# A change to a kernel

A Trainium2 kernel in Tile. Each change is traced through the code before it is run; then its result is given, and at the end why.

## The inputs

From the reference program:

~~~python
D_MODEL = 2048
BATCH = 1
SEQ = 256
DEPTH = 1
MLA_HEADS = 16
MLA_Q_RANK = 512
MLA_KV_RANK = 512
MLA_NOPE = 128
MLA_ROPE = 64
MLA_V = 128
MLA_QK_DIM = MLA_NOPE + MLA_ROPE
ROPE_THETA = 10000.0
FOX_HEADS = 16
FOX_HEAD_DIM = 128
FOX_FORGET_BIAS = 2.0
MLA_WIDTH = MLA_HEADS * MLA_V
FOX_WIDTH = FOX_HEADS * FOX_HEAD_DIM
MIX_WIDTH = MLA_WIDTH + FOX_WIDTH
Q_BLOCK = 128
PEER_HEADS = 8
PEER_QUERY_DIM = 256
PEER_HALF = PEER_QUERY_DIM // 2
PEER_N_KEYS = 128
PEER_N_EXPERTS = PEER_N_KEYS * PEER_N_KEYS
PEER_TOPK = 16
PEER_BLOCK = 128
NORM_EPS = 1e-6
IN_SPLIT_SIZES = (MLA_Q_RANK, MLA_KV_RANK, MLA_ROPE,
                  FOX_WIDTH, FOX_WIDTH, FOX_WIDTH, FOX_HEADS,
                  MLA_WIDTH, FOX_WIDTH)
IN_WIDTH = sum(IN_SPLIT_SIZES)
IN_SPLIT_POINTS = tuple(sum(IN_SPLIT_SIZES[:i + 1]) for i in range(len(IN_SPLIT_SIZES) - 1))
DEPTH_2 = 2
D_MIX = D_MODEL
A_HEADS = 4
A_HEAD_DIM = 128
A_QK_HALF = A_HEAD_DIM // 2
D_A = A_HEADS * A_HEAD_DIM
def setup_inputs(seed=0):
    out = dict(first_inputs(seed))
    for name, value in second_inputs(seed + 1).items():
        if name != "x":
            out[name + "_2"] = value
    return out
def setup_inputs(seed=0):
    import zlib
    import numpy as np
    out = dict(_drawn_inputs(seed))
    spreads = {}
    factors = {'mix_norm_g': 3.51,
     'b_gate': 6.904,
     'mla_q_latent_g': 7.251,
     'mla_kv_latent_g': 6.288,
     'mla_q_norm_g': 7.778,
     'mla_k_norm_g': 7.678,
     'fox_q_norm_g': 5.106,
     'fox_k_norm_g': 5.751,
     'diff_lambda_2': 6.771,
     'diff_head_gain_2': 30.409,
     'conv_b_2': 8.0,
     'conv_ln_g_2': 31.742,
     'conv_ln_b_2': 28.775}
    for name, (base, spread) in spreads.items():
        noise = np.random.default_rng([zlib.crc32(name.encode()), seed]).standard_normal(out[name].shape)
        drawn = base * np.exp(spread * noise) if base else spread * noise
        out[name] = __import__('jax').numpy.asarray(drawn.astype(out[name].dtype))
    for name, factor in factors.items():
        out[name] = (out[name] * factor).astype(out[name].dtype)
    return out
~~~

## The kernel

This version passes the check below. Parts that the changes do not touch are left out, as marked.

~~~python
import math
from contextlib import ExitStack
import numpy as np
import concourse.bass as bass
import concourse.tile as tile
from concourse import mybir
from concourse._compat import with_exitstack
F32 = mybir.dt.float32
F32R = mybir.dt.float32r
BF16 = mybir.dt.bfloat16
I32 = mybir.dt.int32
U32 = mybir.dt.uint32
AF = mybir.ActivationFunctionType
OP = mybir.AluOpType
AX = mybir.AxisListType
P, T, D, TB = 128, 256, 2048, 2
# ... lines 17 to 30 left out
class Task:
    def __init__(self, gen, after, at, apart, lane):
        self.gen, self.after, self.apart, self.lane = gen, [a for a in after if a is not None], apart, lane
        self.due = self.end = at + apart
        self.done = self.started = False
class Tasks:
    def __init__(self, apart, most):
        self.queue, self.apart, self.most, self.tick = [], apart, most, 0
        self.gap, self.free = [0, 0, 0, 0], [0, 0, 0, 0]
    def add(self, gen, after=(), apart=None, lane=0):
        t = Task(gen, list(after), self.tick, self.apart if apart is None else apart, lane)
        self.queue.append(t)
        return t
    def ready(self, t):
        return all(a.done and self.tick >= a.end for a in t.after) and self.tick >= t.due
    def step(self):
        self.tick += 1
        for lane in range(4):
            if self.tick < self.free[lane]:
                continue
            running = sum(t.started for t in self.queue if t.lane == lane)
            for t in self.queue:
                if t.lane != lane or (not t.started and running >= self.most) or not self.ready(t):
                    continue
                t.started = True
                self.free[lane] = max(self.free[lane], self.tick - 1) + self.gap[lane]
                wait = next(t.gen, END)
                if wait is END:
                    t.done, t.end = True, self.tick + t.apart
                    self.queue.remove(t)
                else:
                    t.due = max(t.due, self.tick - 1) + (t.apart if wait is None else wait)
                break
    def flush(self, tasks):
        for t in tasks:
            while not t.done:
                self.step()
# ... lines 68 to 82 stand in the diff
    sidep = ctx.enter_context(tc.tile_pool(name="sidep", bufs=4, space=bass.MemoryType.PSUM))
    dram = ctx.enter_context(tc.tile_pool(name="dram", bufs=1, space=bass.MemoryType.DRAM))
    ctx.enter_context(tc.manual_schedule())
    count = [0]
    def nm(s):
        count[0] += 1
        return f"{s}_{count[0]}"
    def s4(shape, dt=F32):
        return s4p.tile([P] + shape, dt, tag="s4", name=nm("s4"))
    def s2(shape, dt=F32):
        return s2p.tile([P] + shape, dt, tag="s2", name=nm("s2"))
    def small(n):
        t = smp.tile([P, 32], F32, tag="sm", name=nm("sm"))
        return t[:, 0:n]
    def kept(shape, dt=F32, name="kept", p=P):
        if name in SHARED:
            return const.tile([p] + shape, dt, name=nm(name), tag=SHARED[name], bufs=2)
# ... lines 100 to 106 left out
    X = res.tile([P, TB, D], F32, name="X")
    ident = kept([128], name="ident")
    A.dma_start(out=ident, in_=a["cst"][:, 0:128])
    warm = s2([512], BF16)
    V.memset(warm, 0.0)
    A.activation(out=small(1), in_=warm[:, 0:1], func=AF.Square)
# ... lines 113 to 117 left out
    A.dma_start(out=vec[:, 0:VEC["cb"]], in_=a["vec"][:, 0:VEC["cb"]])
# ... lines 119 to 121 left out
        A.dma_start(out=causal[:, c0:c0 + 128], in_=a["cst"][:, 128:256])
    halves = kept([2], name="halves")
    V.tensor_reduce(out=halves, in_=ident.rearrange("p (a b) -> p a b", a=2), axis=AX.X, op=OP.add)
    def vcol(name, i=0):
        return vec[:, VEC[name] + i:VEC[name] + i + 1]
    def copy_scaled(dst, src, scale):
        A.activation(out=dst, in_=src, func=AF.Copy, scale=scale)
    def rsqrt(src, n, scale, eps, post=1.0, between=()):
        between = list(between)
        v, y, b = small(n), small(n), small(n)
        V.tensor_scalar(out=v, in0=src, scalar1=scale, scalar2=eps, op0=OP.mult, op1=OP.add)
# ... lines 133 to 142 left out
        if post != 1.0:
            V.tensor_scalar(out=y, in0=y, scalar1=post, scalar2=None, op0=OP.mult)
        return y
    def split(hi, lo, src):
        A.copy(out=hi, in_=src)
        V.tensor_tensor(out=lo, in0=src, in1=hi.bitcast(F32), op=OP.subtract)
    def split_scaled(hi, lo, src, scale):
        A.activation(out=hi, in_=src, func=AF.Copy, scale=scale)
        V.scalar_tensor_tensor(out=lo, in0=src, scalar=scale, in1=hi.bitcast(F32), op0=OP.mult, op1=OP.subtract)
    def split_rows(hi, lo, src, gain, k):
        for i in range(2):
            A.activation(out=hi[:, i, :], in_=src[:, i, :], func=AF.Copy, scale=vcol(gain, k + i))
# ... lines 155 to 157 left out
    def transposed(src_of, n):
        for c in range(0, n, 2):
            pt = side()
            pv = pt.rearrange("p (c t) -> p c t", c=2)
            for i in range(min(2, n - c)):
                for tb in range(TB):
                    PE.transpose(pv[:, i, tb * P:(tb + 1) * P], src_of(c + i, tb), ident)
            yield pv, c
    XT = {}
    def new_xt():
        XT["h"] = res.tile([P, 16, T], F32R, tag="xh", name=nm("xh"))
        XT["l"] = res.tile([P, 16, T], F32R, tag="xl", name=nm("xl"))
    def xt_chunk(kg, gain):
        xh, xl = XT["h"], XT["l"]
        for pv, c in transposed(lambda c, tb: X[:, tb, (kg * 4 + c) * P:(kg * 4 + c + 1) * P], 4):
            k = kg * 4 + c
            if gain is None:
                split(xh[:, k:k + 2, :], xl[:, k:k + 2, :], pv)
            else:
                split_rows(xh[:, k:k + 2, :], xl[:, k:k + 2, :], pv, gain, k)
    tasks = Tasks(4, 4)
    jobs = []
    def passes(ps, lh, ll, kc, wh, wl, start, stop, tbs, low=None):
        for tb in tbs:
            t = slice(tb * P, (tb + 1) * P)
            if low is not True:
                PE.matmul(ps[tb], lhsT=lh[:, kc, t], rhs=wh, start=start, stop=False)
                PE.matmul(ps[tb], lhsT=lh[:, kc, t], rhs=wl, start=False, stop=False)
            if low is not False:
                PE.matmul(ps[tb], lhsT=ll[:, kc, t], rhs=wh, start=False, stop=stop)
    def block_jobs(srcs, post, get=None, pre=None, need=None, mid=None, first_by_token=False, by_token=False,
# ... lines 189 to 191 left out
        for kg, src in enumerate(srcs):
            def mm(c, wh, wl, tbs, low=None, kg=kg):
                lh, ll = own(kg) if own else get() if get else (XT["h"], XT["l"])
                if kg == 0 and c == 0 and tbs[0] == 0 and not low:
                    st["ps"] = [acc(), acc()]
                kc = kg * 4 + c
                passes(st["ps"], lh, ll, c if own else kc, wh, wl, kc == 0, kc == 4 * n - 1, tbs, low)
            def at_end(*tb):
                post(st["ps"], *tb)
            jobs.append(Job(src, mm, pre=(lambda *tb, kg=kg: pre(kg, *tb)) if pre else None,
                            post=at_end if kg == n - 1 else None, need=need if kg == 0 else None,
                            mid=(lambda kg=kg: mid(kg)) if mid else None,
                            by_token=by_token or (first_by_token and kg == 0)))
    def add_jobs(srcs, get, need, first=None, after=None, last_by_token=False):
        for n, src in enumerate(srcs):
            def post(ps, *tbs, n=n):
                c = slice(n * 512, (n + 1) * 512)
                for tb in tbs or range(TB):
                    if first is None:
                        V.tensor_tensor(out=X[:, tb, c], in0=X[:, tb, c], in1=ps[tb], op=OP.add)
                    else:
                        V.scalar_tensor_tensor(out=X[:, tb, c], in0=X[:, tb, c], scalar=first, in1=ps[tb],
                                               op0=OP.mult, op1=OP.add)
                if after:
                    after(n, *tbs)
            block_jobs([src], post, get=get, need=need, by_token=last_by_token and n == len(srcs) - 1)
    S = {}
# ... lines 219 to 225 left out
    def start_sums(kg):
        junk = s2([512])
        for tb in range(TB):
            A.activation(out=junk, in_=X[:, tb, kg * 512:(kg + 1) * 512], func=AF.Square,
                         accum_out=S["xss"][:, 4 * tb + kg:4 * tb + kg + 1])
    def start_norm():
        rx = kept([TB], name="rx")
        tot = small(2)
        V.tensor_reduce(out=tot, in_=S["xss"].rearrange("p (b i) -> p b i", b=TB), axis=AX.X, op=OP.add)
# ... lines 235 to 238 left out
    def latent_post(name, gain):
        def post(ps):
            raw = s4([TB, 512])
            sq = s4([TB, 512])
            ss = small(2)
            for tb in range(TB):
                copy_scaled(raw[:, tb], ps[tb], rx(tb))
                A.activation(out=sq[:, tb], in_=ps[tb], func=AF.Square, scale=rx(tb), accum_out=ss[:, tb:tb + 1])
            r = kept([TB], name="rl")
            V.tensor_copy(out=r, in_=rsqrt(ss, 2, 1.0 / 512, 1e-6))
            S[name + "_r"] = r
            h, l = s4([4, T], F32R), s4([4, T], F32R)
            S[name] = (h, l)
            def work():
                for pv, c in transposed(lambda c, tb: raw[:, tb, c * P:(c + 1) * P], 4):
                    split_rows(h[:, c:c + 2, :], l[:, c:c + 2, :], pv, gain, c)
                yield END
            S[name + "_t"] = tasks.add(work())
        return post
    def rope_tables():
        posi = kept([TB], I32, "posi")
        G.dma_start(out=posi, in_=a["pos"])
        fr = s2([32])
        G.dma_start(out=fr, in_=row_bcast(a["freq"], 0, 32))
        gains = s2([2, 64])
        G.dma_start(out=gains.rearrange("p a b -> p (a b)"), in_=row_bcast(a["ropeg"], 0, 128))
# ... lines 265 to 280 left out
        A.activation(out=c, in_=r, func=AF.Sin, scale=0.5)
        A.activation(out=r, in_=r, func=AF.Sin)
# ... lines 283 to 304 left out
    def small_job():
        st = {}
        def mm(part, wh, wl, tbs):
            if part == 0:
                st["ps"] = acc()[0:80, 0:T]
            ps = st["ps"]
            for c in range(4):
                kc = part * 4 + c
                h, l = wh[:, c * 80:(c + 1) * 80], wl[:, c * 80:(c + 1) * 80]
                PE.matmul(ps, lhsT=h, rhs=XT["h"][:, kc, :], start=kc == 0, stop=False)
                PE.matmul(ps, lhsT=h, rhs=XT["l"][:, kc, :], start=False, stop=False)
                PE.matmul(ps, lhsT=l, rhs=XT["h"][:, kc, :], start=False, stop=kc == 15)
        def post():
            kT = s2([T])
            A.copy(out=kT[0:80, :], in_=st["ps"])
            kp = kept([TB, 80], name="kp")
            def work():
                pt = side()
                for tb in range(TB):
                    PE.transpose(pt[:, tb * 80:(tb + 1) * 80], kT[0:80, tb * P:(tb + 1) * P], ident[0:80, 0:80])
                for tb in range(TB):
                    copy_scaled(kp[:, tb], pt[:, tb * 80:(tb + 1) * 80], rx(tb))
                yield END
            t = tasks.add(work())
            S["key_t"] = tasks.add(key_work(kp), [S["rope_t"], t])
            S["forget_t"] = tasks.add(forget_work(kp), [t])
        jobs.append(Job(a["wsm"], mm, post=post, cols=1280))
    def key_work(kp):
# ... lines 333 to 335 left out
        V.tensor_reduce(out=ssk, in_=sq, axis=AX.X, op=OP.add)
# ... lines 337 to 340 left out
    def forget_work(kp):
        bf = s2([16])
        G.dma_start(out=bf, in_=row_bcast(a["bforget"], 0, 16))
        tri = s4([TB, T])
        G.dma_start(out=tri.rearrange("p b t -> p (b t)"), in_=a["cst"][:, 256:768])
        z, u, lf = s2([TB, 16]), s2([TB, 16]), s2([TB, 16])
        S["fd"] = dram.tile([16, T], F32, name="fd")
        yield
        V.tensor_tensor(out=z, in0=kp[:, :, 64:80], in1=bf[:, None, :].to_broadcast([P, TB, 16]), op=OP.add)
        A.activation(out=u, in_=z, func=AF.Abs)
        A.activation(out=u, in_=u, func=AF.Exp, scale=-1.0)
        A.activation(out=u, in_=u, func=AF.Ln, bias=1.0)
        V.scalar_tensor_tensor(out=lf, in0=z, scalar=0.0, in1=u, op0=OP.min, op1=OP.subtract)
        yield
        pf = side()[0:16, 0:T]
        for tb in range(TB):
            PE.matmul(pf, lhsT=lf[:, tb], rhs=tri[:, tb, :], start=tb == 0, stop=tb == TB - 1)
        F = s2([T])
        A.activation(out=F[0:16], in_=pf, func=AF.Copy, scale=-1.0)
        G.dma_start(out=S["fd"], in_=F[0:16])
        yield END
    def forget_bias(g):
        f, f0 = s4([4, T]), s2([4, P])
        G.dma_start(out=f.rearrange("p h t -> p (h t)"), in_=row_bcast(S["fd"], 4 * g * T, 4 * T))
# ... lines 365 to 367 left out
        V.tensor_tensor(out=f[:, :, P:T], in0=f[:, :, P:T], in1=mask, op=OP.add)
        S["fbias", g] = (f0, f)
        yield END
    def raw_of(ps, scales=None):
        raw = s4([TB, 512])
        for tb in range(TB):
            if scales is None:
# ... lines 375 to 378 left out
    def head_sums(raw, nh, w):
        sq = s4([TB, nh, w])
        rv = raw.rearrange("p b (h d) -> p b h d", h=nh)
        A.activation(out=sq, in_=rv, func=AF.Square)
        ss = small(TB * nh)
        V.tensor_reduce(out=ss, in_=sq.rearrange("p b h d -> p (b h) d"), axis=AX.X, op=OP.add)
        return ss
    def scale_heads(raw, r, nh, w):
        rv = raw.rearrange("p b (h d) -> p b h d", h=nh)
        V.tensor_tensor(out=rv, in0=rv,
                        in1=r.rearrange("p (b h) -> p b h", b=TB)[:, :, :, None].to_broadcast([P, TB, nh, w]),
                        op=OP.mult)
    def exchange(src):
        gt = s4([TB, 4, 4, 32])
        mem = dram.tile([P, TB, 4, P], F32, name=nm("xm"))
        for tb in range(TB):
            V.transpose(out=gt[:, tb].rearrange("p q b c -> p b q c"), in_=src[:, tb])
        G.dma_start(out=mem, in_=gt.rearrange("p t q b c -> p t q (b c)"))
# ... lines 397 to 403 stand in the diff
    def to_heads(raw, *gains):
        back = yield from exchange(raw)
        dsts = [s4([4, T]) for _ in gains]
        for dst, gain in zip(dsts, gains):
            copy_scaled(by_32(dst), back, gain)
        return dsts if len(dsts) > 1 else dsts[0]
    def fox_norm(key, raw, gain, post):
        def work():
            ss = head_sums(raw, 4, P)
            yield
            r = rsqrt(ss, 8, 1.0 / P, 1e-6, post)
            scale_heads(raw, r, 4, P)
            yield
            S[key] = yield from to_heads(raw, gain)
            yield END
        return work()
    def softmax_block(sc, b0, b1, sums):
        pr = s2([384])
        mx, nmax = small(2), small(2)
        parts = ((slice(0, 128), b0), (slice(128, 384), b1))
        for i, (c, bias) in enumerate(parts):
            V.tensor_tensor_reduce(out=pr[:, c], in0=sc[:, c], in1=bias, scale=1.0, scalar=-3.0e38, op0=OP.add,
                                   op1=OP.max, accum_out=mx[:, i:i + 1])
        V.tensor_scalar(out=nmax, in0=mx, scalar1=-1.0, scalar2=None, op0=OP.mult)
        for i, (c, bias) in enumerate(parts):
# ... lines 429 to 445 left out
    def attention(parts, b0, b1, v, y, h):
        sc = side()
        qk(sc, parts)
# ... lines 449 to 455 left out
        for tb in range(TB):
# ... lines 457 to 459 left out
    def qk(sc, parts):
        for q0, k1, o0 in ((0, P, 0), (P, T, P)):
            for i, (q, k) in enumerate(parts):
                PE.matmul(sc[:, o0:o0 + k1], lhsT=q[:, q0:q0 + P], rhs=k[:, 0:k1], start=i == 0,
                          stop=i == len(parts) - 1)
    def fox_group(g):
# ... lines 466 to 473 left out
        def post_v(ps):
            v = raw_of(ps, rx)
            y = s4([TB, 512])
            S["yf", g] = y
            S["yf_t", g] = []
            def head(h):
                qT, kT = S["fq", g], S["fk", g]
                f0, f = S["fbias", g]
                yield from attention([(qT[:, h], kT[:, h])], f0[:, h], f[:, h], v, y, h)
# ... lines 483 to 488 left out
    def rope_q_jobs():
        ssr = kept([TB, 16], name="ssr")
        for b in range(2):
            def post(ps, b=b):
                r = S["cq_r"]
                raw = raw_of(ps, lambda tb: r[:, tb:tb + 1])
                def work():
                    sq = s4([TB, 8, 64])
                    rv = raw.rearrange("p b (h d) -> p b h d", h=8)
                    A.activation(out=sq, in_=rv, func=AF.Square)
                    V.tensor_reduce(out=ssr[:, :, 8 * b:8 * b + 8], in_=sq, axis=AX.X, op=OP.add)
                    yield
                    dst = s4([TB, 8, 64])
                    rotate(dst, rv, 0, 8)
                    S["qrot", b] = dst
                    S["ssr"] = ssr
                    yield END
                S["qrot_t", b] = tasks.add(work(), [S["rope_t"]])
            block_jobs([a["wqr"][b]], post, get=lambda: S["cq"], need=lambda: [S["cq_t"]])
    def mla_group(g):
        keys = {}
        def rope_T(src, apart):
            dst = s4([2, 2, T]) if apart else s2([2, T])
            sv = src.rearrange("p b h d -> p b (h d)")
            for pv, c in transposed(lambda c, tb: sv[:, tb, c * P:(c + 1) * P], 2):
                if not apart:
                    A.copy(out=dst, in_=pv)
                for i in range(2 if apart else 0):
                    copy_scaled(dst[:, :, i], pv, halves[:, i:i + 1])
            return dst
        def post_q(ps):
            r = S["cq_r"]
            raw = raw_of(ps, lambda tb: r[:, tb:tb + 1])
            def work():
                ss = head_sums(raw, 4, P)
                yield
                ssv = ss.rearrange("p (b h) -> p b h", b=TB)
                V.tensor_tensor(out=ssv, in0=ssv, in1=S["ssr"][:, :, 4 * g:4 * g + 4], op=OP.add)
                r = rsqrt(ss, 8, 1.0 / 192, 1e-6, 192 ** -0.5)
                scale_heads(raw, r, 4, P)
                qr = s2([TB, 4, 64])
                V.tensor_tensor(out=qr, in0=S["qrot", g // 2][:, :, 4 * (g % 2):4 * (g % 2) + 4, :],
                                in1=r.rearrange("p (b h) -> p b h", b=TB)[:, :, :, None].to_broadcast([P, TB, 4, 64]),
                                op=OP.mult)
                yield 9
                qr = rope_T(qr, False)
                S["mq", g] = ((yield from to_heads(raw, vcol("mq"))), qr)
                yield END
            keys["q"] = tasks.add(work(), [S["qrot_t", g // 2]])
        def post_k(ps):
            r = S["ckv_r"]
            raw = raw_of(ps, lambda tb: r[:, tb:tb + 1])
            def work():
                ss = head_sums(raw, 4, P)
                yield
                ssv = ss.rearrange("p (b h) -> p b h", b=TB)
                V.tensor_tensor(out=ssv, in0=ssv, in1=S["ssk"][:, :, None].to_broadcast([P, TB, 4]), op=OP.add)
                r = rsqrt(ss, 8, 1.0 / 192, 1e-6)
                scale_heads(raw, r, 4, P)
                kr = s2([TB, 4, 64])
                V.tensor_tensor(out=kr, in0=S["kr"].to_broadcast([P, TB, 4, 64]),
                                in1=r.rearrange("p (b h) -> p b h", b=TB)[:, :, :, None].to_broadcast([P, TB, 4, 64]),
                                op=OP.mult)
                yield 9
                kr = rope_T(kr, True)
                S["mk", g] = ((yield from to_heads(raw, vcol("mk"))), kr)
                yield END
            keys["k"] = tasks.add(work(), [S["key_t"]])
        def post_v(ps):
            r = S["ckv_r"]
            v = raw_of(ps, lambda tb: r[:, tb:tb + 1])
            y = s4([TB, 512])
            S["ym", g] = y
            S["ym_t", g] = []
            def head(h):
                (qT, qr), (kT, kr) = S["mq", g], S["mk", g]
                parts = [(qT[:, h], kT[:, h]), (qr[:, h // 2], kr[:, h // 2, h % 2])]
                yield from attention(parts, causal[:, 0:128], causal[:, 128:384], v, y, h)
            for h in range(4):
                S["ym_t", g].append(tasks.add(head(h), [keys["q"], keys["k"]]))
        block_jobs([a["wqn"][g]], post_q, get=lambda: S["cq"], need=lambda: [S["cq_t"]])
# ... lines 570 to 586 stand in the diff
        def pre(kg):
            if kg == 0:
                st["b"] = s2([512])
                G.dma_start(out=st["b"], in_=row_bcast(a["bgate"], (b - 14) * 512, 512))
        def post(ps):
            z = s4([TB, 512])
            for tb in range(TB):
                V.scalar_tensor_tensor(out=z[:, tb], in0=ps[tb], scalar=rx(tb), in1=st["b"], op0=OP.mult, op1=OP.add)
            A.activation(out=z, in_=z, func=AF.Tanh, scale=0.5)
            tasks.flush(S["y" + kind + "_t", g])
            y = S["y" + kind, g]
            V.scalar_tensor_tensor(out=z, in0=z, scalar=1.0, in1=y, op0=OP.add, op1=OP.mult)
            merged_task(("m" + kind, g), z)
        block_jobs([a["win"][b, k] for k in range(4)], post, pre=pre)
    def out_jobs(kind, g, after=None):
        key = ("m" + kind, g)
        kg = g + (4 if kind == "f" else 0)
        add_jobs([a["wout"][kg, n] for n in range(4)], lambda: S[key], lambda: [S[key + ("t",)]], after=after)
# ... lines 605 to 631 left out
    jobs[-4].pre = lambda: S.update(clear_t=tasks.add(clear_tables(), apart=8, lane=1))
# ... lines 633 to 639 left out
    def ffn_chunk(n):
# ... lines 641 to 645 left out
        for tb in range(TB):
            A.activation(out=sq, in_=X[:, tb, n * 512:(n + 1) * 512], func=AF.Square,
                         accum_out=S["fss"][:, tb, n:n + 1])
        def work():
            xt_chunk(n, "ffn")
            if n == 3:
                rf = kept([TB], name="rf")
                tot = small(TB)
                V.tensor_reduce(out=tot, in_=S["fss"], axis=AX.X, op=OP.add)
                V.tensor_copy(out=rf, in_=rsqrt(tot, 2, 1.0 / D, 1e-6))
                S["rf"] = rf
            yield END
        S["chunk_t"][n] = tasks.add(work(), apart=3, lane=1)
# ... lines 659 to 664 left out
    def keys_load():
        kk = [s4([8, 128]) for _ in range(2)]
        for i in range(2):
            G.dma_start(out=kk[i].rearrange("p a b -> p (a b)"), in_=a["keys"][:, i * 1024:(i + 1) * 1024])
# ... lines 669 to 676 left out
    def peer_q_jobs():
# ... lines 678 to 682 left out
        for b in range(4):
            def post(ps, b=b):
                raw = raw_of(ps, rf)
                sc = s4([TB, 4, 128])
                def work():
                    qT = s4([4, T])
                    for pv, c in transposed(lambda c, tb: raw[:, tb, c * P:(c + 1) * P], 4):
                        A.copy(out=qT[:, c:c + 2, :], in_=pv)
                    yield
                    kk = S["keys"][b // 2]
                    for tb in range(TB):
                        pt = side()
                        for c in range(4):
                            PE.matmul(pt[:, c * P:(c + 1) * P], lhsT=qT[:, c, tb * P:(tb + 1) * P],
                                      rhs=kk[:, 4 * (b % 2) + c, :], start=True, stop=True)
                        A.copy(out=sc[:, tb], in_=pt.rearrange("p (c n) -> p c n", c=4))
                    yield END
                t = tasks.add(work(), apart=3)
# ... lines 701 to 720 left out
            block_jobs([a["wpq"][b, k] for k in range(4)], post, pre=peer_pace if b == 0 else None)
    def route(tb, b):
# ... lines 723 to 731 left out
        A.activation(out=gate, in_=gate, func=AF.Exp)
# ... lines 733 to 736 left out
        V.tensor_reduce(out=sm, in_=gate, axis=AX.X, op=OP.add)
        V.reciprocal(out=rs, in_=sm)
        V.tensor_tensor(out=gate, in0=gate, in1=rs[:, :, None].to_broadcast([P, 2, 16]), op=OP.mult)
        for i in range(2):
# ... lines 741 to 744 left out
            V.tensor_reduce(out=ie[:, i], in_=eq, axis=AX.X, op=OP.add)
            yield
        V.scalar_tensor_tensor(out=abf[:, 0], in0=ie[:, 0], scalar=32.0,
                               in1=S["lane"][:, None, :].to_broadcast([P, 2, 16]), op0=OP.mult, op1=OP.add)
# ... lines 749 to 756 left out
    def scatter(b):
        for h in (2 * b, 2 * b + 1):
            for k in range(8):
                for q, gd in enumerate(S["gd"]):
                    pick = S["pick"][q // 2][:, q % 2]
                    G.indirect_dma_start(
# ... lines 763 to 767 left out
    def clear_tables():
        S["gd"] = [dram.tile([P, 2, P * 32], F32, name=f"gd{q}") for q in range(T // QT)]
# ... lines 770 to 775 left out
    def expert_in_jobs(g):
        def post(ps):
            ga = s4([TB, 512])
            for tb in range(TB):
                A.activation(out=ga[:, tb], in_=ps[tb], func=AF.Gelu, scale=rf(tb))
            gt = s4([TB, 4, 4, 32])
            S["ad", g] = dram.tile([P, TB, 4, P], F32, name=f"ad{g}")
            def work():
                for tb in range(TB):
                    V.transpose(out=gt[:, tb].rearrange("p q b c -> p b q c"), in_=ga[:, tb])
                    yield
                G.dma_start(out=S["ad", g], in_=gt.rearrange("p t q b c -> p t q (b c)"))
                yield END
            tasks.add(work(), (), 1)
        block_jobs([a["ut"][g, k] for k in range(4)], post)
    def weights_load(g):
        tasks.flush(S["gates_t"])
        aT, gg = s4([TB, 4, 4 * 32]), s4([T // QT, 2, 4 * 32])
        for q in range(4):
            G.dma_start(out=aT[32 * q:32 * q + 32],
                        in_=S["ad", g][:, :, q].rearrange("(i r) t x -> r t i x", i=4))
        for q, gd in enumerate(S["gd"]):
            G.dma_start(out=gg[:, q], in_=gd[:, :, g * 4 * 32:(g + 1) * 4 * 32])
        S["loaded", g] = (aT, gg)
    def weigh(g):
        def work():
            aT, gg = S["loaded", g]
            h, l = s4([4, T], F32R), s4([4, T], F32R)
            av = aT.rearrange("p t i x -> p (t i x)")
            V.tensor_tensor(out=av, in0=av, in1=gg.rearrange("p q i x -> p (q i x)"), op=OP.mult)
            hv, lv = (x.rearrange("p b (g c) -> p g b c", c=32) for x in (h, l))
            split(hv, lv, aT.rearrange("p t i (b c) -> p (t i) b c", b=4))
            S["W", g] = (h, l)
            yield END
        S["W_t", g] = tasks.add(work(), (), 1, 1)
    def expert_out_jobs(pair, after=None):
        gs = (2 * pair, 2 * pair + 1)
        n0 = len(jobs)
        for n in range(4):
            def post(ps, n=n):
                c = slice(n * 512, (n + 1) * 512)
                for tb in range(TB):
                    V.tensor_tensor(out=X[:, tb, c], in0=X[:, tb, c], in1=ps[tb], op=OP.add)
                if after:
                    after(n)
# ... lines 821 to 837 left out
    def peer_start():
        iota, lane = kept([16], name="iota"), kept([16], name="lane")
# ... lines 840 to 850 left out
    def x_chunk(n):
# ... lines 852 to 854 left out
        def work():
            xt_chunk(n, None)
            yield END
        S["chunk_t"][n] = tasks.add(work(), apart=3, lane=1)
    for pair in range(16):
        expert_out_jobs(pair, after=x_chunk if pair == 15 else None)
    def bias_tables():
        oh, ohr = s2([384]), s2([384], F32R)
        G.dma_start(out=oh[0:96], in_=a["oh"])
        rb = s2([12])
        V.memset(rb[0:96], 0.0)
        G.dma_start(out=rb[0:32], in_=a["relb"])
        G.dma_start(out=rb[32:36], in_=a["kind"])
        G.dma_start(out=rb[64:96], in_=a["relb"])
# ... lines 869 to 871 left out
        A.copy(out=ohr[0:96], in_=oh[0:96])
        A.copy(out=rbr, in_=rb[0:96])
        V.tensor_tensor(out=rbr[64:96], in0=rb[64:96], in1=rbr[64:96].bitcast(F32), op=OP.subtract)
        yield
        for h0 in range(0, 12, 2):
# ... lines 877 to 882 left out
            G.dma_start(out=bass.AP(tensor=scr.tensor, offset=scr.offset + h0 * P * 384,
# ... lines 884 to 886 left out
        for i in range(3):
            bt = s4([4, T])
            G.dma_start(out=bt, in_=bass.AP(tensor=scr.tensor, offset=scr.offset + 4 * i * P * 384 + 127,
                                            ap=[[383, P], [P * 384, 4], [1, T]]))
            S["bias"].append(bt)
        yield END
    def lambdas():
        dl = s2([2, 4, 64])
        G.dma_start(out=dl.rearrange("p a b c -> p (a b c)"), in_=row_bcast(a["dlam"], 0, 512))
# ... lines 896 to 900 left out
        V.tensor_reduce(out=e, in_=pr.rearrange("p l i d -> p (l i) d"), axis=AX.X, op=OP.add)
        A.activation(out=e, in_=e, func=AF.Exp)
# ... lines 903 to 918 left out
    def layer(ly):
        w = a["w2"]
        L = {}
        def heads_post(name, *gains):
            def post(ps):
                raw = raw_of(ps)
                def work():
                    L[name] = yield from to_heads(raw, *gains)
                    yield END
                L[name + "_t"] = tasks.add(work(), apart=11)
            return post
        def silu_gate(ps, y, key, scale, tag):
            th = s4([TB, 512])
            for tb in range(TB):
                A.activation(out=th[:, tb], in_=ps[tb], func=AF.Tanh, scale=0.5)
# ... lines 934 to 936 left out
            merged_task((key, ly), th, scale)
        def diff_post(ps):
            v = raw_of(ps)
            y = s4([TB, 512])
            L["ya"] = y
            ts = []
            def head(h):
# ... lines 944 to 953 left out
                V.tensor_scalar(out=rs[1], in0=rs[1], scalar1=S["lam"][:, ly:ly + 1], scalar2=None, op0=OP.mult)
# ... lines 955 to 974 left out
        def dil_post(b):
            def post(ps):
                v = raw_of(ps)
                y = s4([TB, 512])
                L["yb", b] = y
                L[f"b{b}_t"] = []
                def head(h):
                    q, k = L[f"bq{b}"], L[f"bk{b}"]
                    sc = side()
                    qk(sc, [(q[:, h], k[:, h])])
                    sums, r = small(2), small(2)
                    pr = softmax_block(sc, *head_bias(4 + 4 * b + h), sums)
                    V.reciprocal(out=r, in_=sums)
                    yield 7
                    pts = weights_transposed(pr)
                    yield 7
                    o = values(pts, v, h)
                    for tb in range(TB):
                        V.tensor_scalar(out=y[:, tb, h * P:(h + 1) * P], in0=o[:, tb * P:(tb + 1) * P],
                                        scalar1=r[:, tb:tb + 1], scalar2=0.5, op0=OP.mult, op1=OP.mult)
                    yield END
                for h in range(4):
                    L[f"b{b}_t"].append(tasks.add(head(h), [L[f"bq{b}_t"], L[f"bk{b}_t"], S["bias_t"]]))
            return post
        def conv_u(ps):
            L["cu"] = raw_of(ps)
        def conv_glu(ps):
            u = L["cu"]
            th = s4([TB, 512])
            for tb in range(TB):
                A.activation(out=th[:, tb], in_=ps[tb], func=AF.Tanh, scale=0.5)
            V.scalar_tensor_tensor(out=u, in0=th, scalar=1.0, in1=u, op0=OP.add, op1=OP.mult)
            pads = [s4([2, 288]) for _ in range(2)]
            for pad in pads:
                V.memset(pad[:, :, 0:30], 0.0)
            def work():
                for pv, c in transposed(lambda c, tb: u[:, tb, c * P:(c + 1) * P], 4):
                    A.activation(out=pads[c // 2][:, :, 30:286], in_=pv, func=AF.Copy, scale=0.5)
                yield
                cv = s4([4, T])
                for c in range(4):
                    pad = pads[c // 2][:, c % 2]
                    def tapw(k):
                        return vcol("dw", (ly * 4 + c) * 31 + k)
                    V.tensor_scalar(out=cv[:, c], in0=pad[:, 0:T], scalar1=tapw(0),
                                    scalar2=vcol("cb", ly * 4 + c), op0=OP.mult, op1=OP.add)
                    for k in range(1, 31):
                        V.scalar_tensor_tensor(out=cv[:, c], in0=pad[:, k:k + T], scalar=tapw(k), in1=cv[:, c],
# ... lines 1023 to 1026 left out
                hn = s4([TB, 512])
# ... lines 1028 to 1042 left out
                h, l = s4([4, T], F32R), s4([4, T], F32R)
                for pv, c in transposed(lambda c, tb: hn[:, tb, c * P:(c + 1) * P], 4):
                    z, th = s2([2, T]), s2([2, T])
                    for i in range(2):
                        j = ly * 4 + c + i
                        V.tensor_scalar(out=z[:, i], in0=pv[:, i], scalar1=vcol("cg", j), scalar2=vcol("cbeta", j),
                                        op0=OP.mult, op1=OP.add)
                    A.activation(out=th, in_=z, func=AF.Tanh, scale=0.5)
                    V.scalar_tensor_tensor(out=th, in0=th, scalar=1.0, in1=z, op0=OP.add, op1=OP.mult)
                    A.activation(out=h[:, c:c + 2], in_=th, func=AF.Copy, scale=0.5)
# ... lines 1053 to 1056 left out
            L["conv_t"] = tasks.add(work(), lane=2)
# ... lines 1058 to 1060 left out
        def pre_first(kg, *tb):
            if ly == 0:
# ... lines 1063 to 1069 left out
        def blk(i, post, pre=None, first_by_token=False):
            block_jobs([w[ly, i, k] for k in range(4)], post, pre=pre, first_by_token=first_by_token)
        blk(12, conv_u, pre_first, ly > 0)
# ... lines 1073 to 1082 left out
        blk(3, lambda ps: silu_gate(ps, lambda: L["ya"], "oa", S["hg"][:, ly:ly + 1], "a"))
        blk(10, lambda ps: silu_gate(ps, lambda: L["yb", 0], "ob0", None, "b0"))
        block_jobs([a["pw"][ly]], pw_post, get=lambda: L["cT"], need=lambda: [L["conv_t"]])
        blk(14, lambda ps: silu_gate(ps, lambda: L["yc"], "oc", None, "c"))
        def outs(kg, key, first=None, after=None):
            add_jobs([a["wo2"][ly, kg, n] for n in range(4)], lambda: S[key, ly], lambda: [S[key, ly, "t"]],
                     first=first, after=after, last_by_token=after is not None)
        outs(0, "oa", first=ALPHA)
        blk(11, lambda ps: silu_gate(ps, lambda: L["yb", 1], "ob1", None, "b1"))
        outs(1, "ob0")
        outs(3, "oc")
        def stats(n, *tbs):
            if n == 0:
                S["lst"] = kept([TB, 4, 6], name="lst")
                S["ln"] = kept([TB, 2], name="mv")
                A.activation(out=small(1), in_=vec[:, 0:1], func=AF.Sqrt)
                for c in range(4):
                    gb = S["gb", c] = s4([2, 512])
                    for i, src in enumerate((a["lng"], a["lnb"])):
# ... lines 1102 to 1112 stand in the diff
        xc = X[:, tb, cols(n)]
        V.scalar_tensor_tensor(out=xc, in0=xc, scalar=S["ln"][:, tb, 0:1], in1=S["gb", n][:, 0], op0=OP.subtract,
                               op1=OP.mult)
# ... lines 1116 to 1125 stand in the diff
        V.tensor_scalar(out=h, in0=v, scalar1=-0.5, scalar2=None, op0=OP.mult)
        yield
        A.activation(out=y, in_=v, func=AF.Sqrt)
        yield
        V.reciprocal(out=y, in_=y)
        V.scalar_tensor_tensor(out=h, in0=h, scalar=y, in1=y, op0=OP.mult, op1=OP.mult)
        V.scalar_tensor_tensor(out=y, in0=h, scalar=1.5, in1=y, op0=OP.add, op1=OP.mult)
        S["lnr", tb] = y
        yield
    def xt_block(tb):
        pt = side()
        pv = pt.rearrange("p (c t) -> p c t", c=4)
        for c in range(4):
            PE.transpose(pv[:, c, :], X[:, tb, c * P:(c + 1) * P], ident)
        h, l = (XT[k][:, 0:4, tb * P:(tb + 1) * P] for k in "hl")
        A.copy(out=h, in_=pv)
        return lambda: V.tensor_tensor(out=l, in0=pv, in1=h.bitcast(F32), op=OP.subtract)
    def norm_first(tb):
        S["rstd"] = rstd(tb)
        next(S["rstd"])
        if tb == 0:
            next(S["rstd"])
            centred(0, 0)
            next(S["rstd"])
            scaled(0, 0)
    def norm_chunk(n):
        for tb in range(TB):
            centred(n, tb)
        for tb in range(TB):
            scaled(n, tb)
    def norm_ahead(kg, tb=None):
        if tb == 0:
# ... lines 1158 to 1160 left out
            next(S["rstd"])
            warm_up(2)
            low()
            centred(0, 1)
            next(S["rstd"])
            scaled(0, 1)
        elif tb == 1:
            xt_block(1)()
            norm_chunk(1)
        else:
            xt_chunk(kg, None)
            if kg < 3:
                norm_chunk(kg + 1)
    def store(n, tb):
        nc.sync.dma_start(out=out[tb * P:(tb + 1) * P, cols(n)], in_=X[:, tb, cols(n)])
    def norm_last(tb):
# ... lines 1177 to 1205 stand in the diff
            n = jobs[i].cols // cuts
            raws[i] = wp.tile([P, 2048], F32, tag="raw", name=nm("raw"), bufs=AHEAD)
            for c in range(0, jobs[i].cols, n):
                nc.sync.dma_start(out=raws[i][:, c:c + n], in_=jobs[i].src[:, c:c + n])
    def convert(piece):
        i, q = divmod(piece, 4)
        if i < len(jobs):
            c = jobs[i].cols // 4
            h = wp.tile([P, 512], F32R, tag="hi", name=nm("hi"), bufs=PIECES + 1)
            l = wp.tile([P, 512], F32R, tag="lo", name=nm("lo"), bufs=PIECES + 1)
            split(h[:, 0:c], l[:, 0:c], raws[i][:, q * c:(q + 1) * c])
            parts[piece] = (h[:, 0:c], l[:, 0:c])
            if q == 3:
                raws.pop(i)
                load(i + AHEAD)
    def load_x(n):
        c = slice(n * 512, (n + 1) * 512)
        nc.sync.dma_start(out=X[:, :, c], in_=a["x"][:, c].rearrange("(b p) d -> p b d", p=P))
    warm_up(6)
# ... lines 1225 to 1233 stand in the diff
    made = [0]
    def convert_to(n):
        while made[0] < n:
            convert(made[0])
            made[0] += 1
    convert_to(4)
# ... lines 1240 to 1245 stand in the diff
            for tb in range(TB):
                if job.pre:
                    job.pre(tb)
                for low in (False, True):
                    for q in range(4):
                        if tb > 0 and low and job.pre:
                            convert_to(4 * i + q + PIECES + 1)
                        job.mm(q, *parts[4 * i + q], (tb,), low)
                    tasks.step()
                if job.post:
                    job.post(tb)
            for q in range(4):
                parts.pop(4 * i + q)
            continue
        if job.pre:
            job.pre()
        for q in range(4):
            if i > 0 or q > 1:
                convert_to(4 * i + q + PIECES + 1)
            job.mm(q, *parts.pop(4 * i + q), range(TB))
            if q == 1 and job.mid:
                job.mid()
            if q == 3 and job.post:
                job.post()
# ... lines 1270 to 1277 left out
def _columns(v):
    v = np.asarray(v)
    return np.ascontiguousarray(v.reshape(-1, P).T)
def _constants():
# ... lines 1282 to 1285 left out
    t = np.arange(T)
    for tb in range(TB):
        cst[:, 256 + tb * T:256 + (tb + 1) * T] = (tb * P + i)[:, None] <= t[None, :]
# ... lines 1289 to 1307 left out
def _layout(inputs):
    i = {k: np.asarray(v) for k, v in inputs.items()}
    arr = {}
    arr["x"] = i["x"].reshape(T, D)
    arr["pos"] = i["positions"].reshape(TB, P).T
# ... lines 1313 to 1325 left out
    arr["ut"] = _tiles(i["peer_u"][0].T)
    arr["pv"] = _rows(i["peer_v"][0])
# ... lines 1328 to 1345 left out
def kernel(**inputs):
    import concourse.bacc as bacc
    from concourse.bass_utils import run_bass_kernel_spmd
# ... lines 1349 to 1352 left out
    out = nc.dram_tensor("out_0_dram", (T, D), F32, kind="ExternalOutput").ap()
# ... lines 1354 to 1356 left out
    return r.results[0]["out_0_dram"].reshape(1, T, D)
~~~

## The check

Each version is built for the chip and then run in the instruction-level simulator with its race detector on. The run must end, and the outputs must be finite and agree with the reference within bounds. A version can fail by a data race, a semaphore race, a deadlock, NaN or inf, wrong values, a read of memory that it has not written, or a refusal by the build. The simulator fills memory that was never written with NaN and refuses most reads of bytes that still belong to an earlier tile. Tile gives a tile its slot at its first write; tiles of one tag take their slots in the order in which the code first writes them, while other ready work may be reordered; a deadlock over slots is found when the kernel is built.

## Change 1, to the kernel above

~~~diff
--- before.py
+++ after.py
@@ -68,15 +68,15 @@
 class Job:
     def __init__(self, src, mm, pre=None, post=None, need=None, cols=2048, mid=None, by_token=False):
         self.src, self.mm, self.pre, self.post, self.need, self.cols, self.mid = src, mm, pre, post, need, cols, mid
-        self.by_token = by_token
+        self.by_token, self.twin = by_token, False
 @with_exitstack
 def hybrid_block_kernel(ctx: ExitStack, tc: tile.TileContext, a: dict, out: bass.AP):
     nc = tc.nc
     V, A, G, PE = nc.vector, nc.scalar, nc.gpsimd, nc.tensor
     const = ctx.enter_context(tc.tile_pool(name="const", bufs=1))
     res = ctx.enter_context(tc.tile_pool(name="res", bufs=1))
-    wp = ctx.enter_context(tc.tile_pool(name="wp", bufs=4))
-    s4p = ctx.enter_context(tc.tile_pool(name="s4p", bufs=16))
+    wp = ctx.enter_context(tc.tile_pool(name="wp", bufs=3))
+    s4p = ctx.enter_context(tc.tile_pool(name="s4p", bufs=18))
     s2p = ctx.enter_context(tc.tile_pool(name="s2p", bufs=7))
     smp = ctx.enter_context(tc.tile_pool(name="smp", bufs=24))
     accp = ctx.enter_context(tc.tile_pool(name="accp", bufs=4, space=bass.MemoryType.PSUM))
@@ -397,7 +397,7 @@
         back = gt.rearrange("p t i b c -> p t i (b c)")
         for q in range(4):
             G.dma_start(out=back[32 * q:32 * q + 32], in_=mem[:, :, q].rearrange("(i r) t x -> r t i x", i=4))
-        yield 12
+        yield 18
         return back.rearrange("p t i (b c) -> p (t i) b c", b=4)
     def by_32(dst):
         return dst.rearrange("p b (g c) -> p g b c", c=32)
@@ -570,17 +570,16 @@
         block_jobs([a["wkn"][g]], post_k, get=lambda: S["ckv"], need=lambda: [S["ckv_t"]])
         block_jobs([a["wv"][g]], post_v, get=lambda: S["ckv"])
     def merged_task(key, m, scale=None):
+        h, l = s4([4, T], F32R), s4([4, T], F32R)
+        S[key] = (h, l)
         def work():
-            back = yield from exchange(m)
-            h, l = s4([4, T], F32R), s4([4, T], F32R)
-            S[key] = (h, l)
-            if scale is None:
-                split(by_32(h), by_32(l), back)
-            else:
-                for b in range(4):
-                    split_scaled(by_32(h)[:, :, b], by_32(l)[:, :, b], back[:, :, b], scale)
+            for pv, c in transposed(lambda c, tb: m[:, tb, c * P:(c + 1) * P], 4):
+                if scale is None:
+                    split(h[:, c:c + 2, :], l[:, c:c + 2, :], pv)
+                else:
+                    split_scaled(h[:, c:c + 2, :], l[:, c:c + 2, :], pv, scale)
             yield END
-        S[key + ("t",)] = tasks.add(work(), apart=2, lane=1)
+        S[key + ("t",)] = tasks.add(work(), apart=7, lane=1)
     def gate_jobs(kind, g):
         b = 14 + g + (4 if kind == "f" else 0)
         st = {}
@@ -1102,11 +1101,12 @@
                         nc.sync.dma_start(out=gb[:, i], in_=row_bcast(src, ly * D + c * 512, 512))
             for tb in tbs or range(TB):
                 V.bn_stats(out=S["lst"][:, tb, n, :], in_=X[:, tb, n * 512:(n + 1) * 512])
-            if tbs:
+            if n == 3:
                 tb = tbs[0]
                 V.bn_aggr(out=S["ln"][:, tb], in_=S["lst"][:, tb].rearrange("p a b -> p (a b)"))
                 (norm_first if ly == 0 else norm_last)(tb)
         outs(2, "ob1", after=stats)
+        jobs[-2].twin = ly == 1
     def cols(n):
         return slice(n * 512, (n + 1) * 512)
     def centred(n, tb):
@@ -1116,10 +1116,6 @@
     def scaled(n, tb):
         xc = X[:, tb, cols(n)]
         V.scalar_tensor_tensor(out=xc, in0=xc, scalar=S["lnr", tb], in1=S["gb", n][:, 1], op0=OP.mult, op1=OP.add)
-    def scaled_beside(n, tb):
-        xc = X[:, tb, cols(n)]
-        A.activation(out=xc, in_=xc, func=AF.Copy, scale=S["lnr", tb])
-        G.tensor_tensor(out=xc, in0=xc, in1=S["gb", n][:, 1], op=OP.add)
     def rstd(tb):
         v, h, y = small(1), small(1), small(1)
         V.tensor_scalar(out=v, in0=S["ln"][:, tb, 1:2], scalar1=1e-5, scalar2=None, op0=OP.add)
@@ -1177,29 +1173,16 @@
         r = rstd(tb)
         next(r)
         next(r)
-        if tb == 0:
-            centred(0, 0)
-            next(r)
-            scaled_beside(0, 0)
-            for n in (1, 2):
-                centred(n, 0)
-                scaled_beside(n, 0)
-        else:
-            centred(3, 0)
-            next(r)
-            scaled_beside(3, 0)
-            for n in (0, 1):
-                centred(n, 1)
-                scaled_beside(n, 1)
-            for n in (2, 3):
-                centred(n, 1)
-            for n in (2, 3):
-                scaled(n, 1)
-            for b, n in ((0, 0), (0, 1), (0, 2), (0, 3), (1, 0), (1, 2), (1, 1), (1, 3)):
-                store(n, b)
+        centred(0, tb)
+        next(r)
+        for n in range(4):
+            scaled(n, tb)
+            store(n, tb)
+            if n < 3:
+                centred(n + 1, tb)
     layer(0)
     layer(1)
-    AHEAD, PIECES = 4, 7
+    AHEAD, PIECES = 3, 7
     raws, parts = {}, {}
     def load(i, cuts=1):
         if i < len(jobs):
@@ -1225,9 +1208,10 @@
     for tb in range(TB):
         nc.sync.dma_start(out=X[:, tb, 0:512], in_=a["x"][tb * P:(tb + 1) * P, 0:512])
     load(0, 4)
-    for i in range(1, AHEAD):
+    for i in range(1, 4):
         load_x(i)
-        load(i)
+        if i < AHEAD:
+            load(i)
     A.dma_start(out=vec[:, VEC["cb"]:], in_=a["vec"][:, VEC["cb"]:])
     start(0)
     warm_up(5)
@@ -1240,6 +1224,14 @@
     for i, job in enumerate(jobs):
         if job.need:
             tasks.flush(job.need())
+        if job.twin:
+            convert_to(4 * i + 8)
+            for tb in range(TB):
+                for j in (i, i + 1):
+                    for q in range(4):
+                        jobs[j].mm(q, *parts[4 * j + q], (tb,))
+                    jobs[j].post(tb)
+            break
         if job.by_token:
             if not job.pre:
                 convert_to(4 * i + PIECES + 1)
~~~

### Trace

1. The diff, hunk by hunk.
   - `Job` gains `twin=False`. `wp` bufs go 4→3 and `s4p` bufs 16→18, with 4 KiB per s4 slot.
   - `exchange` yields 18 instead of 12.
   - `merged_task` drops the exchange (its `gt` tile and DRAM `mem`). It now uses `transposed`, which takes two side PSUM tiles. `h, l` are named outside `work`, `S[key]` is set at once, and apart goes 2→7 on lane 1.
   - `stats` tests `n == 3` instead of `tbs`, and `jobs[-2].twin = ly == 1` is set.
   - `scaled_beside` is removed, with its GpSimd adds.
   - `norm_last` becomes one loop per token block, with stores inside it.
   - `AHEAD` goes 4→3, so tag raw has 3 slots of 8 KiB. The opening loop still loads x chunks 1..3.
   - The main loop gains a twin branch that ends with `break`.

2. Space. `raws[i] = wp.tile([P, 2048], F32, ... bufs=AHEAD)` is 8192 B per slot, so 4→3 frees 8192 B. The largest s4 shapes are `[4, T]` and `[TB, 512]` at 4096 B, so two more slots take 8192 B. Tags hi and lo carry their own `bufs=PIECES + 1`, so the pool default of 3 does not reach them. The net change over the printed tags is 0 B, and PSUM stays at 4+4 banks.

3. Does every `raws[i]` exist when it is converted? The opening issues `load(0, 4)`, then i=1: x1, load 1; i=2: x2, load 2; i=3: x3 only. `convert_to(4)` reaches piece 3 with q=3, pops raw 0 and calls `load(3)`. That tile takes raw 0's slot, whose four splits were issued just before. A middle trip: piece 4·50+3 pops 50 and loads 53, while 51 and 52 are held, so three slots suffice. At the end `if i < len(jobs)` stops the loads. X columns 1536..2047 are still loaded by `load_x(3)`.

4. Layout of the new merged operand. The old path put token block i, column c, feature b·128+32q+r at partition 32q+r, position (b, t·128+32i+c). The new path has `PE.transpose(pv[:, i, tb * P:(tb + 1) * P], src_of(c + i, tb), ident)`. That puts feature (c+i)·128+p at partition p, token tb·128+column. With c=0 this fills h[:, 0:2], with c=2 h[:, 2:4], which is the same layout as before. The pv shape [P,2,256] equals h[:, c:c+2, :]. The scale `S["hg"][:, ly:ly+1]` is one value per partition, previously applied for every b, and it is applied the same way for both chunks.

5. Legality. ScalarE reads the PSUM pv and writes SBUF. VectorE has one tensor input in PSUM (src) and `hi.bitcast(F32)` in SBUF, which stays within the one-PSUM-tensor-input limit in the Trainium skill's PSUM page. Each side tile takes four fp32 transposes at 256·i+128·tb columns, 512 in all, exactly one bank. Nothing accumulates across them, so cleared written-bits do no harm. A transpose writing a bank that ScalarE reads would be a collision, but both target one tile, and Tile orders same-bank accesses of two engines.

6. Could a job read `S[key]` before it is written, now that the name exists early? `out_jobs` and `outs` both pass a need of `[S[key + ("t",)]]`, and `if job.need: tasks.flush(job.need())` runs before the first mm. The flush steps until `t.done`. The task has no intermediate yield, so done means both split pairs were issued. A slot is taken at the first write, so early `tile()` calls hold nothing.

7. Slot pressure on s4. A merged task formerly held z for 2 ticks, then gt and back for at least 12, then h, l. It now holds z for 7 ticks and then h, l, so its load is smaller before h, l and h, l arrive sooner. `to_heads` keeps the exchanged tile 6 ticks longer per task, and lane 0 admits at most four started tasks. Up to four such tiles may overlap further, and queued raw tiles may wait longer behind them. Two added slots and the shorter merged path stand against this. Could all 18 be live with the freeing read issued later? The per-tick counts of several stages sit in omitted lines (565-605, 936-974, 1270-1277), so this cannot be totalled. It stays as residual risk of a slot deadlock.

8. Ordering by timing. Consumers of `to_heads` results run through `after` lists: `[keys["q"], keys["k"]]`, and `[L[f"bq{b}_t"], L[f"bk{b}_t"], S["bias_t"]]`. `ready` demands `a.done`, so a longer yield cannot expose a missing key there. Fox heads have their list in omitted lines.

9. Twin placement. `outs(2, "ob1", after=stats)` appends n=0..3, so `jobs[-2]` is n=2 and `jobs[-1]` is n=3. For ly=0 the flag is False. For ly=1 nothing printed is appended later, so i = N-2 and the `break` skips only N-1, which the branch handles itself. Job N-1's need names the same task as job N-2's, already flushed.

10. Pieces in the twin. The previous job ended with convert_to(4(i-1)+3+8)=4i+7 and popped its own parts. `convert_to(4 * i + 8)` adds piece 4i+7. Held are 4i..4i+7, eight pieces for eight hi and eight lo slots; the slot taken belonged to piece 4i-1, whose last matmul was already issued. No cycle arises.

11. PSUM in the twin. At tb=0, q=0 each job runs `st["ps"] = [acc(), acc()]` because low is None; at tb=1 the test `tbs[0] == 0` fails and the pair survives. First writes go: n2 tb0, n3 tb0, n2 tb1, n3 tb1, four accs for four banks, and job i-1's accs were read by its post. Each group runs kc 0..3 with start at 0 and stop on the last low pass, and each has its own bank.

12. Statistics. Trip tb=0, j=i: X[:,0,chunk 2] is summed and bn_stats (0,2) written; n≠3, so no aggregate. Under the old `if tbs:` it would have aggregated too soon, and the new test prevents that. Trip j=i+1: chunk 3 gives (0,3), then bn_aggr reads four entries, with (0,0) and (0,1) from earlier jobs. tb=1 is alike. In layer 0, n=3 is still by token through `last_by_token`, so `tbs[0]` exists.

13. `norm_last`. Two `next` calls reach past the Sqrt, and the third sets `S["lnr", tb]` before `scaled(0, tb)`. For n=0: scaled, store, centred(1); n=3: scaled, store, no centred. Each chunk is centred once, scaled once and stored once, eight stores over both calls. The store follows the VectorE write of the same bytes, and Tile supplies that wait. The centred writes touch other columns or another token block. The removed GpSimd adds are replaced by the beta add inside `scaled`.

14. Weighing. No printed line yields a fault. The riskiest new access is the twin's tb=1 use of parts and accumulators, closed by the eight-slot count and by `tbs[0] == 0`. What remains is the unsummable s4 slot pressure from the yield of 18, which would show as a deadlock at build. The forecast is that the version passes.

Verdict before the run: it passes the check (chance of passing: 83 in 100).

### Result

The version passed the check. It also gave the right result on a Trainium2 chip.

## Why change 1 passed

A near version produced NaN or inf:

~~~text
NonfiniteError: side_73_338 has 32768 nan elements, 100%
~~~

From that version to this one:

~~~diff
--- before.py
+++ after.py
@@ -1209,7 +1209,8 @@
         nc.sync.dma_start(out=X[:, tb, 0:512], in_=a["x"][tb * P:(tb + 1) * P, 0:512])
     load(0, 4)
-    for i in range(1, AHEAD):
+    for i in range(1, 4):
         load_x(i)
-        load(i)
+        if i < AHEAD:
+            load(i)
     A.dma_start(out=vec[:, VEC["cb"]:], in_=a["vec"][:, VEC["cb"]:])
     start(0)
~~~

With `AHEAD` at 3, the opening loop could most easily have broken. It served two purposes: bringing in the raw weights and bringing in the remaining three column chunks of `X`. The passing version writes `for i in range(1, 4):` with `load_x(i)` always and `load(i)` only under `if i < AHEAD:`. So x chunks 1, 2 and 3 are all loaded, while raw tiles 0, 1 and 2 fill three slots and `convert` calls `load(3)` after piece 3.

The near version kept `range(1, AHEAD)`, which is 1 and 2 once `AHEAD` is 3. `load_x(3)` was never called, so columns 1536 to 2047 of `X` stayed unwritten, and the simulator fills such memory with NaN. The transposes in `xt_chunk` carry them into a side tile. The message reports 32768 NaN elements in `side_73_338`, all of what was checked. That equals 128 × 256, the size of the `src[:, i, :]` that `split_rows` reads on ScalarE, so that read is the likely place; the message names no instruction. The NaN rule is the simulator's and the missing load is in the code.

The trace in hindsight. The forecast was right. Step 3 decided it: it ran the opening loop by hand, found "i=3: x3 only", and closed with "X columns 1536..2047 are still loaded by `load_x(3)`", exactly the bytes the near version lacks. Step 14 ranked the twin branch as riskiest, though the near run broke at the loads.

Some of step 7's line ranges are false. Step 7 counts lines 565-605 among the omitted ones, but lines 565 to 604 are printed or stand in the diff, and the omission there runs from 605 to 631. The forecast does not rest on that range. The recounts hold: 8192 B freed and taken, eight pieces 4i to 4i+7 in eight slots, four accumulators, eight stores.

The result settles step 7's open doubt over 18 s4 slots with `yield 18`: the build found no deadlock. Step 7 rested on left-out lines for its totals, and step 8 did for the Fox heads.

To carry over. When a prefetch depth such as `AHEAD` is lowered, list every loop it bounds and check whether any also loads data whose count is fixed by the tensor, here the column chunks of `X`.
